# A change to a kernel

A Trainium2 kernel in Tile. Each change is traced through the code before it is run; then its result is given, and at the end why.

## The inputs

From the reference program:

~~~python
D_MODEL = 1024
BATCH = 1
SEQ = 1024
DEPTH = 2
GRID_W = 64
CTX_LEN = 256
N_EVEN = (DEPTH + 1) // 2
N_ODD = DEPTH // 2
LRU_W = D_MODEL // 2
LRU_HEADS = 8
LRU_HD = LRU_W // LRU_HEADS
LRU_C = 8.0
CONV_W = 4
CONV_LEFT = 2
FFT_W = D_MODEL - LRU_W
FFT_GROUPS = 8
FFT_GD = FFT_W // FFT_GROUPS
AB_IN = 2 * LRU_W + FFT_W
NA_HEADS = 16
NA_HD = D_MODEL // NA_HEADS
NA_KH = 8
NA_KW = 16
FFN_HIDDEN = -(-8 * D_MODEL // (3 * 256)) * 256
EPS = 1e-6
kernel_name = 'hybrid_rglru_fnet_natten_dit_block'
_drawn_inputs = setup_inputs
def setup_inputs(seed: int = 0) -> dict:
    key = jax.random.key(seed)
    ks = jax.random.split(key, 25)
    D, F = D_MODEL, FFN_HIDDEN
    u = jax.random.uniform(ks[20], (N_EVEN, 2, LRU_W), jnp.float32, minval=0.9, maxval=0.999)
    a0 = u ** (1.0 / LRU_C)
    return {
        'x': _normal(ks[0], (BATCH, SEQ, D), 1.0),
        'c': _normal(ks[1], (BATCH, D), 1.0),
        'ctx': _normal(ks[2], (BATCH, CTX_LEN, D), 1.0),
        'c_ctx': _normal(ks[3], (D,), 1.0),
        'w_mod': _normal(ks[4], (DEPTH, D, 6 * D), 0.5 * D ** -0.5),
        'b_mod': _normal(ks[5], (DEPTH, 6 * D), 0.02),
        'g_pre_mix': 1.0 + _normal(ks[6], (DEPTH, D), 0.02),
        'g_post_mix': 1.0 + _normal(ks[7], (DEPTH, D), 0.02),
        'g_pre_ffn': 1.0 + _normal(ks[8], (DEPTH, D), 0.02),
        'g_post_ffn': 1.0 + _normal(ks[9], (DEPTH, D), 0.02),
        'w_ffn_gate': _normal(ks[10], (DEPTH, D, F), D ** -0.5),
        'w_ffn_up': _normal(ks[11], (DEPTH, D, F), D ** -0.5),
        'w_ffn_down': _normal(ks[12], (DEPTH, F, D), F ** -0.5),
        'w_in_ab': _normal(ks[13], (N_EVEN, D, AB_IN), D ** -0.5),
        'conv_w': _normal(ks[14], (N_EVEN, CONV_W, LRU_W), CONV_W ** -0.5),
        'conv_b': _normal(ks[15], (N_EVEN, LRU_W), 0.02),
        'lru_w_a': _normal(ks[16], (N_EVEN, 2, LRU_HEADS, LRU_HD, LRU_HD), LRU_HD ** -0.5),
        'lru_b_a': _normal(ks[17], (N_EVEN, 2, LRU_W), 0.02),
        'lru_w_i': _normal(ks[18], (N_EVEN, 2, LRU_HEADS, LRU_HD, LRU_HD), LRU_HD ** -0.5),
        'lru_b_i': _normal(ks[19], (N_EVEN, 2, LRU_W), 0.02),
        'lru_lam': jnp.log(a0) - jnp.log1p(-a0),
        'w_out_ab': _normal(ks[21], (N_EVEN, LRU_W + FFT_W, D), (LRU_W + FFT_W) ** -0.5),
        'w_qkv_na': _normal(ks[22], (N_ODD, D, 3 * D), D ** -0.5),
        'rpb_na': _normal(ks[23], (N_ODD, NA_HEADS, 2 * NA_KH - 1, 2 * NA_KW - 1), 0.1),
        'w_out_na': _normal(ks[24], (N_ODD, D, D), D ** -0.5),
    }
def setup_inputs(seed=0):
    import zlib
    import numpy as np
    out = dict(_drawn_inputs(seed))
    spreads = {}
    factors = {'g_pre_mix': 6.827,
     'g_post_mix': 6.564,
     'g_pre_ffn': 5.192,
     'g_post_ffn': 7.08,
     'lru_b_a': 8.0,
     'lru_b_i': 8.0,
     'rpb_na': 8.0}
    for name, (base, spread) in spreads.items():
        noise = np.random.default_rng([zlib.crc32(name.encode()), seed]).standard_normal(out[name].shape)
        drawn = base * np.exp(spread * noise) if base else spread * noise
        out[name] = __import__('jax').numpy.asarray(drawn.astype(out[name].dtype))
    for name, factor in factors.items():
        out[name] = (out[name] * factor).astype(out[name].dtype)
    return out
~~~

## The kernel

This version passes the check below. Parts that the changes do not touch are left out, as marked.

~~~python
from contextlib import ExitStack
import numpy as np
import concourse.bass as bass
import concourse.tile as tile
from concourse import mybir
F32 = mybir.dt.float32
F32R = mybir.dt.float32r
BF16 = mybir.dt.bfloat16
AF = mybir.ActivationFunctionType
ALU = mybir.AluOpType
PSUM = bass.MemoryType.PSUM
DRAM = bass.MemoryType.DRAM
P = 128
D = 1024
T = 1024
L = 256
TT = T + L
KD = D // P
NF = 22
HEADS = 16
EPS = 1e-6
# ... lines 22 to 27 stand in the diff
ASIDE = ("qd", "kd", "bias")
NU = 28
DW = 4
DS = (1, 2, 1, 1)
DUS = (1, 2, 2, 1)
DU = 1
DH = 2
NR = 4
# ... lines 36 to 56 left out
class Ahead:
    def __init__(self, loads, depth, ready=None):
        self.loads, self.depth, self.ready, self.got, self.at, self.done = list(loads), depth, ready, [], 0, 0
    def take(self):
        self.at += 1
        return self[self.at - 1]
# ... lines 63 to 70 left out
    def load(self, n):
        while len(self.got) < min(n, len(self.loads)):
            self.got.append(self.loads[len(self.got)]())
    def run(self, n):
        for i in range(self.at, self.at + n):
# ... lines 76 to 82 left out
class Blocks:
    def __init__(self, kern, l, i=1, row=None):
        self.kern, self.l, self.i, self.u, self.kept = kern, l, i, {}, []
        self.row = row or kern.row
# ... lines 87 to 90 left out
    def turned(self, xs, k):
        kern = self.kern
        ps = kern.t(kern.pp, [P, 512], F32, "g")
        for q, x in enumerate(xs):
# ... lines 95 to 102 left out
    def first(self, rows):
        for k in range(4):
            self.first_of(rows, k)
    def first_of(self, rows, k):
        kern = self.kern
        nc = kern.nc
        xs = [rows[m] for m in range(4)]
        r = kern.row()
        c11, b21 = r[:, :512], r[:, 512:]
        self.kept.append((c11, b21))
        ps = self.turned(xs, k)
        scale, bias = self.vectors(k)
        u = self.unit("B11", k)
        nc.scalar.activation(c11, ps, AF.Copy, scale=scale)
# ... lines 117 to 121 left out
    def second(self, rows):
        for k in range(4):
            self.second_of(rows, k)
    def second_of(self, rows, k):
        kern = self.kern
        xs = [rows[m] for m in range(4, 8)]
# ... lines 128 to 134 left out
        ps = self.turned(xs, k)
        self.modulated(ps, k, b12)
        c11, b21 = self.kept[k]
        r1, r2, r3, r4 = (kern.t(kern.yp, [P, 512], F32, "y", bufs=kern.ny) for _ in range(4))
        kern.nc.vector.scalar_tensor_tensor(r1, ps, self.vectors(k)[0], c11, op0=ALU.mult, op1=sub)
# ... lines 140 to 146 left out
class Weights:
    def __init__(self, kern, l, cx):
        self.kern, self.l, self.at, self.extra, self.apart = kern, l, 0 if cx else 512, None, {}
    def tile(self, tag, n, dt=F32R):
        return self.kern.t(self.apart.get(tag, self.kern.uw), [P, 2, n], dt, tag)
# ... lines 152 to 155 left out
        self.raw = [kern.t(pool if n in EX else kern.uw, [P, 1024], F32, n) for n in ("rg", "ru")]
        for i in range(2):
            kern.nc.sync.dma_start(out=self.raw[i], in_=kern.a["w_gu"][self.l, f, i])
    def sums(self):
        rg, ru = self.raw
        h1, h2 = slice(0, 512), slice(512, 1024)
# ... lines 162 to 176 left out
    def up(self):
        u, b = self.tile("up", 1024), self.at
# ... lines 179 to 184 left out
        self.raw = [kern.t(kern.uw, [P, 1024], F32, n) for n in ("rg", "ru")]
        for i in range(2):
            kern.nc.sync.dma_start(out=self.raw[i], in_=kern.a["w_qk"][8 * i + j])
class PostNorm:
# ... lines 189 to 196 left out
    def done(self, i, half, c, y=None):
# ... lines 198 to 200 left out
        g = self.gains[1 if m < 0 else 0][:, 512 * half:512 * half + 512]
# ... lines 202 to 210 left out
        st = kern.t(kern.small, [P, 1], F32, "ss", bufs=8)
        nc.gpsimd.tensor_tensor(st, ss[:, 0:1], ss[:, 1:2], op=ALU.add)
        r = kern.rstd_of(st)
        x1, x2 = (x[:, 512 * h:512 * h + 512] for h in (1 - half, half))
# ... lines 215 to 224 left out
class Kernel:
    def __init__(self, ctx, tc, a, out, dbg=None, stage=99):
        self.ctx, self.tc, self.nc, self.a, self.out = ctx, tc, tc.nc, a, out
# ... lines 228 to 231 left out
    def pool(self, name, bufs=1, space=None, side=None, stack=None):
# ... lines 233 to 239 left out
        return (stack or self.ctx).enter_context(self.tc.tile_pool(**kw))
    def t(self, pool, shape, dt=F32, tag=None, bufs=None):
        self.uid += 1
        kw = {"name": f"{tag}_{self.uid}", "tag": tag}
        if bufs is not None:
            kw["bufs"] = bufs
        return pool.tile(list(shape), dt, **kw)
    def open_w(self):
        st = self.w_stack = ExitStack()
# ... lines 249 to 259 left out
    def split(self, src, hi, lo, eng="act"):
# ... lines 261 to 263 left out
        self.spl.append((i, j))
    def before(self, first, then):
        info = mybir.DependencyInfo(mybir.DependencyClass.NoSync, mybir.DependencyReason.DATA)
        self.tc.add_manual_dep(then.ins, first.ins.name, info, reason="issue order")
    def wunit(self, src):
        raw = self.t(self.wraw, [P, 1024], F32, "wr")
# ... lines 270 to 274 left out
        raw = self.raw()
        self.nc.sync.dma_start(out=raw, in_=src)
        return lambda: self.halves(raw, unit)
    def halves(self, raw, unit=None):
# ... lines 279 to 285 left out
        nc.tensor.matmul(ps, lhs[0], rhs[0], start=start, stop=False)
        nc.tensor.matmul(ps, lhs[0], rhs[1], start=False, stop=False)
        nc.tensor.matmul(ps, lhs[1], rhs[0], start=False, stop=stop)
# ... lines 289 to 294 left out
    def open_mraw(self, n=3):
        self.mraw_stack = ExitStack()
        self.mraw = self.pool("mraw", bufs=n, side="left", stack=self.mraw_stack)
    def setup(self):
# ... lines 299 to 304 left out
        self.cc = self.t(cp, [P, KD, 2], F32, "cc")
        nc.sync.dma_start(out=self.cc, in_=a["cc"])
        self.gpre = self.t(cp, [P, 2, 2, KD], F32, "gpre")
        nc.sync.dma_start(out=self.gpre, in_=a["gpre"])
        self.ones = self.t(cp, [P, 2, 32], F32, "ones")
        nc.vector.memset(self.ones, 0.0)
        for w in range(2):
            nc.vector.memset(self.ones[:, w, w:w + 1], 1.0)
# ... lines 313 to 316 left out
        self.sil = self.t(cp, [P, KD, 32], F32, "sil")
        nc.vector.memset(self.sil, 0.0)
        nc.scalar.activation(self.sil[:, :, 0:2], self.cc, AF.Silu)
        self.mt = [self.t(cp, [P, 6, 2, KD], F32, f"mt{l}") for l in range(2)]
        self.G = [[self.t(cp, [P, 2, KD], F32, f"G{l}{i}") for i in range(2)] for l in range(2)]
        self.junk = self.t(cp, [P, D], BF16, "junk")
        self.modp = self.pool("modp", side="left")
        self.open_mraw()
        self.open_w()
        self.dram = self.pool("dram", space=DRAM)
        self.x1 = {m: self.t(self.dram, [P, D], F32, f"x1_{m}") for m in range(-2, 8)}
        self.x2 = {m: self.t(self.dram, [P, D], F32, f"x2_{m}") for m in range(-2, 8)}
        self.x3 = {m: self.t(self.dram, [P, D], F32, f"x3_{m}") for m in range(8)}
        self.mg = {}
    def mod_load(self, l, g, k, j):
        c = 2048 * g + 512 * j
# ... lines 333 to 351 stand in the diff
        st = {"acc": {}}
        def add_up(j, ks):
            for k in ks:
# ... lines 355 to 361 stand in the diff
                        nc.vector.tensor_scalar(acc, raw, s, None, op0=ALU.mult)
                    else:
                        nc.vector.scalar_tensor_tensor(acc, raw, s, acc, op0=ALU.mult, op1=ALU.add)
# ... lines 365 to 370 stand in the diff
        def step(j, h):
            if h == 0 and j > 0:
                sum_up(j - 1)
            add_up(j, range(4 * h, 4 * h + 4))
        def last():
            sum_up(3)
            st["mr"] = self.mod_row(l, g, st["ps"])
        return ([lambda j=j, h=h: step(j, h) for j in range(4) for h in range(2)]
                + [last, lambda: self.mod_finish(l, g, st["mr"], pp, tag)])
    def mod_row(self, l, g, ps):
        nc, a = self.nc, self.a
        bias = self.t(self.mraw, [P, 512], F32, "mraw")
        nc.sync.dma_start(out=bias, in_=a["bmod"][l, g])
        mr = self.t(self.modp, [P, 512], F32, f"mg{max(g, 1)}")
        nc.vector.tensor_tensor(mr, ps, bias, op=ALU.add)
        return mr
    def mod_finish(self, l, g, mr, pp, tag):
        nc, a = self.nc, self.a
        tp = self.t(pp, [P, 4, P], F32, tag)
        for s in range(4):
            nc.tensor.transpose(tp[:, s, :], mr[:, s * P:(s + 1) * P], self.ident)
        src = tp.rearrange("p s (v kk r) -> p v kk s r", v=2, kk=2)
        for w in range(2):
            for v in range(2):
                nc.vector.tensor_copy(self.mt[l][:, 2 * g + v, w, :].rearrange("p (kk s) -> p kk s", kk=2), src[:, v, :, :, w])
        if g == 0 or g == 2:
            i, vs = (0, 1) if g == 0 else (1, 4)
            for w in range(2):
                nc.vector.scalar_tensor_tensor(self.G[l][i][:, w, :], self.mt[l][:, vs, w, :], 1.0, self.gpre[:, l, i, :],
                                               op0=ALU.add, op1=ALU.mult)
        if g > 0:
            gp = self.t(self.mraw, [P, 512], F32, "mraw")
            nc.sync.dma_start(out=gp, in_=a["gpost"][l])
            nc.vector.tensor_tensor(mr, mr, gp, op=ALU.mult)
            self.mg[l, g] = mr
    def gain_rows(self, l, g, w, pool, pp, tag):
# ... lines 407 to 409 left out
        for h in range(2):
            j = h + (0 if g == 1 else 2)
            ps = self.t(pp, [P, 512], F32, tag)
            nc.tensor.matmul(ps, self.sel[32 * j:32 * j + 2, w, :], mg[32 * j:32 * j + 2, :], start=True, stop=True,
                             tile_position=(32 * j, 0))
# ... lines 415 to 432 left out
    def mixer(self):
# ... lines 434 to 445 left out
        def load_x(m):
            xt[m] = self.t(sp, [P, D], F32, f"x{m}")
            nc.sync.dma_start(out=xt[m], in_=a["ctx"][(m + 2) * P:(m + 3) * P, :] if m < 0 else a["x"][m * P:(m + 1) * P, :])
        mrp = self.pool("mraw0", bufs=10, side="left", stack=sstack)
        segs = ((0, L, (-2, -1), 1), (L, 512, (0, 1, 2, 3), 0), (L + 512, 512, (4, 5, 6, 7), 0))
        for k in range(KD):
            for s in range(3):
                hT[k, s] = self.t(hpool, [P, 2, segs[s][1]], F32R, f"h{k}_{s}")
        def unit(k, s):
            _, n, ms, w = segs[s]
            ps = self.t(tp, [P, 512], F32, "t")
            for i, m in enumerate(ms):
                nc.tensor.transpose(ps[:, i * P:(i + 1) * P], xt[m][:, k * P:(k + 1) * P], self.ident)
            u = hT[k, s]
            self.modulate_split(ps, 0, 0, k, ((0, n, w),), (hfp, "hf"), u[:, 0], u[:, 1])
        def quarter(q):
            st = {}
            def step(r):
                if r == 0:
# ... lines 465 to 477 stand in the diff
                pt = self.t(tp, [P, 4, P], F32, "t")
                for i in range(4):
                    nc.tensor.matmul(pt[:, i, :], mr[:, i * P:(i + 1) * P], self.sel[:, :, 0:64], start=True, stop=True)
                src = pt.rearrange("p (v i) (w r) -> p v i w r", v=2, w=2)
                c = slice(2 * q, 2 * q + 2)
                for w in range(2):
                    nc.vector.tensor_copy(self.mt[0][:, 0:2, w, c], src[:, :, :, w, 0])
# ... lines 485 to 494 left out
        first = (0, 4)
# ... lines 496 to 498 left out
        raw = self.t(self.wraw, [P, 1024], F32, "wr")
# ... lines 500 to 502 left out
        w0.append(self.wunit(a["w_ug"][4]))
        early = {i: [self.t(z0p, [P, 512], F32, "z", bufs=4) for _ in range(2)] for i in first}
        def early_mm(k, s, which=(0, 1)):
            u, n = hT[k, s], segs[s][1]
            for x in which:
                w = w0[x]
                self.mm3(early[first[x]][s][:, :n], (w[:, 0, k * P:(k + 1) * P], w[:, 1, k * P:(k + 1) * P]),
                         (u[:, 0], u[:, 1]), k == 0, k == KD - 1)
# ... lines 511 to 514 left out
        for q in range(4):
# ... lines 516 to 527 left out
            else:
# ... lines 529 to 532 left out
                for z, c in enumerate(cur):
# ... lines 534 to 536 left out
        for i in first:
            early[i].append(self.t(z0p, [P, 512], F32, "m", bufs=2))
        for k in range(KD):
            if k + 2 < KD:
                unit(k + 2, 2)
            early_mm(k, 2, (0,))
        for k in range(KD):
            early_mm(k, 2, (1,))
        sstack.close()
        self.mraw_stack.close()
        z0stack.close()
        zp = self.pool("ps_z", bufs=6, space=PSUM, stack=ps_stack)
# ... lines 549 to 555 stand in the diff
        lam = self.t(ep, [P, 8], F32, "lam")
        nc.sync.dma_start(out=lam, in_=a["lam"])
        lb = self.t(ep, [P, 2, 2, 4], F32, "lb")
        nc.sync.dma_start(out=lb, in_=a["lrub"])
        cw = self.t(ep, [P, 5, 4], F32, "cw")
        nc.sync.dma_start(out=cw, in_=a["convp"])
        e8 = self.t(ep, [P, 8], F32, "e8")
        nc.vector.memset(e8, float(np.e))
# ... lines 564 to 585 left out
        def evac(ps, dst, at):
            with tc.high_priority(HIPRI):
                for s, o in enumerate(at):
                    nc.scalar.activation(dst[:, o:o + segs[s][1]], ps[s][:, :segs[s][1]], AF.Copy)
        def in_proj(i):
# ... lines 591 to 594 left out
            out = [self.t(zp, [P, 512], F32, "z") for _ in range(3)]
            for k in range(KD):
                lhs = (w[:, 0, k * P:(k + 1) * P], w[:, 1, k * P:(k + 1) * P])
                st, sp_ = k == 0, k == KD - 1
# ... lines 599 to 606 left out
        def lru_in(ct):
# ... lines 608 to 627 left out
            for o, n in CH:
                u = self.t(lp, [P, 2, n], F32R, f"us{n}", bufs=2 if n == 512 else 1)
                self.split(uc[:, o:o + n], u[:, 0, :n], u[:, 1, :n])
                us.append(u)
        def lru_unit(ct, d):
            uc, us, gw = ucs[ct], uss[ct], gws[ct]
            if d == 0:
                rx[ct] = self.t(rxp, [P, TT], F32, f"rx{ct}")
            r = rx[ct]
            col = d * 4 + ct
            rg = self.t(lp, [P, TT], F32, "gt0")
            ig = self.t(lp, [P, TT], F32, "gt1")
            sq = self.t(lp, [P, TT], F32, "sq", bufs=1)
            for ci in range(3):
                o, n = CH[ci]
                u = us[ci]
                for q, gt in enumerate((rg, ig)):
# ... lines 645 to 651 left out
            nc.vector.tensor_tensor(ig, ig, uc[:, :TT], op=ALU.mult)
# ... lines 653 to 656 left out
            else:
                for o, n, init in ((0, L, 0.0), (L, T, sq[:, 0:1])):
# ... lines 659 to 663 left out
        gd = [self.t(self.dram, [P, TT], F32, f"gd{ct}") for ct in range(4)]
        def gate_tile(ct):
# ... lines 666 to 668 left out
            nc.sync.dma_start(out=gd[ct], in_=g[:, :TT])
        def gate_mul(ct):
            g = self.t(lp, [P, TT], F32, "gt0")
            nc.sync.dma_start(out=g[:, :TT], in_=gd[ct])
            nc.scalar.activation(g[:, :TT], g[:, :TT], AF.Gelu_apprx_tanh)
            nc.vector.tensor_tensor(rx[ct], rx[ct], g[:, :TT], op=ALU.mult)
        fz = []
        def fourier_in(j):
# ... lines 677 to 680 left out
            for s, o in enumerate((0, 256, 768)):
# ... lines 682 to 687 left out
            fz.append(z)
# ... lines 689 to 714 left out
        fp = self.pool("four", side="right", stack=fstack)
        ab, abc, er = [], [], []
        for q in range(2):
            ab.append(self.t(fp, [P, 4, 640], F32R, f"ab{q}"))
            abc.append(self.t(fp, [P, 2, 640], F32R, f"abc{q}"))
            er.append(self.t(fp, [1, 384], F32R, f"er{q}"))
# ... lines 721 to 764 left out
        for j in range(4):
# ... lines 766 to 769 left out
            for o, f in runs:
                for i in range(4):
                    for p, q in ((0, 0), (0, 1), (1, 0)):
                        ops.append((ab[p][:, i, o:o + P], tabs[f + "x"][q][:, i, :]))
                if f == "c":
                    for p in range(2):
                        ops.append((er[p][:, o:o + P], altr))
                for i in range(2):
                    for p, q in ((0, 0), (0, 1), (1, 0)):
                        opc.append((abc[p][:, i, o:o + P], tabs[f + "c_"][q][:, i, :]))
            for n, (l, r) in enumerate(ops):
                nc.tensor.matmul(px, l, r, start=(n == 0), stop=(n == len(ops) - 1))
            for n, (l, r) in enumerate(opc):
# ... lines 783 to 799 left out
            yf.append(y)
# ... lines 801 to 813 left out
    def tok_block(self, ntile, nk, act, post, mid=None, fillers=(), start=0, every=1, order=None, apart=0, then=None):
        us = Ahead([lambda k=k, half=half: act(k, half) for half in range(2) for k in range(nk)], self.du)
        def mm(ps, i, j, w):
            u = us[j][i // 4]
            c = slice(i % 4 * P, i % 4 * P + P)
            k = j % nk
            self.mm3(ps, (u[:, 0, c], u[:, 1, c]), (w[:, 0], w[:, 1]), k == 0, k == nk - 1)
        for half in range(2):
            if half == 1:
# ... lines 823 to 825 left out
            last = apart if half and order else 0
            tag = "g" if half and ntile == 4 and last < nk and not fillers else "d"
            ps = {}
            for j in range(half * nk, half * nk + nk - last):
                w = self.ws.take()
                for i in order or range(ntile):
                    if j == half * nk:
                        ps[i] = self.t(self.pp, [P, 512], F32, tag if i < 4 else "g")
# ... lines 834 to 849 left out
    def out_proj0(self, store, mid_last, cxp, then):
        nc, a = self.nc, self.a
        gg = [self.gain_rows(0, 1, w, self.yp, self.pp, "g") for w in range(2)]
        last = {}
# ... lines 854 to 870 left out
        for bi, ms in enumerate((BLOCKS[0], BLOCKS[1] + CTX)):
# ... lines 872 to 907 left out
        st = self.main_stack = ExitStack()
        self.pp = self.pool("ps_main", bufs=4, space=PSUM, stack=st)
# ... lines 910 to 917 left out
        st = self.y_stack = ExitStack()
# ... lines 919 to 947 left out
    def ffn_up(self, l, W, T, hd, cx=None, fillers=()):
        nc, pp = self.nc, self.pp
        st = ExitStack()
# ... lines 951 to 955 left out
        def prod(w, x, tag):
            ps = self.t(pp, [P, 512], F32, tag)
            u, at = W.u[w]
# ... lines 959 to 963 left out
        def plain(w1, w2):
            ps = self.t(pp, [P, 512], F32, "d")
            for k in range(KD):
                u, at = W.u[w2 if k // 4 else w1]
# ... lines 968 to 1044 left out
    def ffn_down(self, l, blocks, hd, src, store, gg, fillers=((), ()), start=(0, 0), every=(1, 1), between=None):
# ... lines 1046 to 1057 left out
        for b, ms in enumerate(blocks):
            if b and between:
                between()
            def act(k, half, b=b, ms=ms):
                u = [self.unit()]
                with self.tc.issue_after(self.last[0].ins) if b + half + k == 0 else ExitStack():
                    self.split(h[NF // 2 * (2 * b + half) + k // 2][:, k % 2], u[0][:, 0], u[0][:, 1])
                if len(ms) > 4:
                    u.append(self.unit())
                    self.split(hc[nc4 * half + k // 4][:, k % 4 * L:k % 4 * L + L], u[1][:, 0, :L], u[1][:, 1, :L])
# ... lines 1068 to 1070 left out
    def ffn_down1(self, l, hd, src, store):
        nc, pp = self.nc, self.pp
        st = ExitStack()
# ... lines 1074 to 1090 left out
        sums = {1: ((0, 0), (0, 1), (0, 0)), 2: ((0, 0), (1, 1), (0, 0)), 3: ((1, 0), (1, 0), (0, 0)), 4: ((0, 1), (1, 1), (0, 1))}
        def ahead(n):
            p, k = divmod(n, K)
# ... lines 1094 to 1096 left out
        def xload(n):
            p, k = divmod(n, K)
# ... lines 1099 to 1101 left out
        def wsplit(n):
            p, k = divmod(n, K)
            _, r, c = prods[p]
# ... lines 1105 to 1107 left out
        with self.tc.high_priority(HP):
            ahead(0)
            xs.load(DX[0])
            if HS:
# ... lines 1112 to 1114 left out
                for last, n, i in zip(self.last, MD, zip(*self.spl)):
                    for j in i[:n]:
                        self.before(j, last)
# ... lines 1118 to 1141 left out
        def mm(ps, i, u, v, k):
            c = slice(i * P, i * P + P)
            self.mm3(ps, (u[:, 0, c], u[:, 1, c]), (v[:, 0], v[:, 1]), k == 0, k == K - 1)
        for p in range(7):
            ps = [self.t(pp, [P, 512], F32, "dg"[p % 2]) for _ in range(4)]
# ... lines 1147 to 1151 left out
            for k in range(K):
                ahead(n0 + k)
                if n0 + k == 2:
                    gg.append(self.gain_rows(l, 2, 0, cp, pp, "g"))
# ... lines 1156 to 1162 left out
                else:
                    kept.append((u, v))
            for i in range(4):
                for z, (u, v) in enumerate(kept):
# ... lines 1167 to 1170 left out
    def value_loads(self, unit, s1):
# ... lines 1172 to 1199 left out
        sums = [lambda f=f, k=k: f(k) for f in (sum1, sum2, sum4, sum3) for k in range(4)]
        last = [lambda r=r, c=c, k=k: self.wload(src(r, c, k), unit) for r, c in ((1, 1), (0, 0), (1, 0)) for k in range(4)]
        return plain + sums + last
    def values_of(self, vp, tb, rows, cx):
        nc, pp = self.nc, self.pp
# ... lines 1205 to 1207 left out
        def put(m, half, c):
# ... lines 1209 to 1212 left out
            nc.sync.dma_start(out=self.vd[:, m + 2, half].rearrange("p z c -> p (z c)"), in_=c)
        def mm(ps, u, w, start, stop):
            for i, p in enumerate(ps):
                c = slice(i * P, i * P + P)
                self.mm3(p, (u[:, 0, c], u[:, 1, c]), (w[:, 0], w[:, 1]), start, stop)
        def banks(tag, n=4):
            return [self.t(pp, [P, 512], F32, tag) for _ in range(n)]
        def context(c):
            g = banks("g", 2)
            for k in range(KD):
                mm(g, cx[k], self.ws.take(), k == 0, k == KD - 1)
            for i, m in enumerate(CTX):
                put(m, c, g[i])
        context(1)
        for r in range(2):
            d = banks("d")
            for k in range(4):
                mm(d, tb.u[("B11", "B21")[r], k], self.ws.take(), k == 0, k == 3)
            if r == 0:
                for i in range(4):
                    nc.scalar.activation(p1[i], d[i], AF.Copy)
                tb.second(rows)
# ... lines 1235 to 1238 left out
        def product(tag, name):
            ps = banks(tag)
            for k in range(4):
                mm(ps, tb.u[name, k], self.ws.take(), k == 0, k == 3)
            return enumerate(ps)
        pool = nc.gpsimd.tensor_tensor
        for i, ps in product("g", "T1"):
            nc.scalar.activation(p5[i], ps, AF.Copy)
        u4 = [self.t(self.yp, [P, 512], F32, "y", bufs=self.ny) for _ in range(4)]
        for i, ps in product("d", "T2"):
            dve(p1[i], ps, p1[i], op=add)
            pool(u4[i], p1[i], p5[i], op=add)
        for i, ps in product("g", "B22"):
            dve(u4[i], ps, u4[i], op=add)
            put(4 + i, 0, u4[i])
        for i, ps in product("d", "T3"):
# ... lines 1255 to 1257 left out
        for i, ps in product("g", "T4"):
# ... lines 1259 to 1261 left out
    def queries_and_keys(self, W, T, cx):
        nc, pp = self.nc, self.pp
        st = ExitStack()
        tp = self.pool("qt", side="left", stack=st)
# ... lines 1266 to 1273 left out
        def prod(w, x, tag):
            ps = self.t(pp, [P, 512], F32, tag)
            u, at = W.u[w]
            for k in range(4):
                c = slice(at + k * P, at + k * P + P)
# ... lines 1279 to 1281 left out
        for j in range(8):
            q, kt = self.qd[j], self.kd[j]
# ... lines 1284 to 1308 left out
            put(hb, 1.0, kt[:, :, L + 512:])
            ps = prod("A22", "T4", "g")
            dve(ua, ps, ua, op=add)
            put(ua, 1.0, kt[:, :, L:L + 512])
            ps = self.t(pp, [P, 512], F32, "d")
            for k in range(KD):
                u, at = W.u["A22" if k // 4 else "A21"]
                c = slice(at + k % 4 * P, at + k % 4 * P + P)
                self.mm3(ps[:, :L], (u[:, 0, c], u[:, 1, c]), (cx[k][:, 0], cx[k][:, 1]), k == 0, k == KD - 1)
            put(ps[:, :L], 1.0, kt[:, :, 0:L])
# ... lines 1319 to 1321 left out
    def attention(self):
        nc, a = self.nc, self.a
        st = ExitStack()
        def pin(i):
            self.tc.keep_in_program_order(i)
            return i
# ... lines 1328 to 1333 left out
        size = {"qd": 2, "kd": 2, "vd": 2, "s": SBUFS}
        pools = {n: self.pool(n, bufs=size.get(n, 1), side="right" if n in ASIDE else "left", stack=st) for n in ORDER.split()}
        ptp, vd, bp, sp, kd, qd = (pools[n] for n in ("pt", "vd", "bias", "s", "kd", "qd"))
        bint = [self.t(bp, [P, 896], F32, f"bi{i}") for i in range(2)]
        bedge = [self.t(bp, [P, 512], F32, f"be{e}") for e in range(2)]
        for b in bint:
            nc.gpsimd.memset(b[:, 0:256], 0.0)
            nc.gpsimd.memset(b[:, 640:896], 0.0)
        nc.gpsimd.memset(bedge[0][:, 256:512], 0.0)
        nc.gpsimd.memset(bedge[1][:, 0:256], 0.0)
# ... lines 1344 to 1394 stand in the diff
            bias = bedge[0] if i == 0 else bedge[1] if i == 7 else bi[:, 256:896] if i % 2 == 0 else bi[:, 0:640]
            s = self.t(sp, [P, 640], F32, "s")
            mx = self.t(self.small, [P, 1], F32, "mx", bufs=8)
            sm = self.t(self.small, [P, 1], F32, "sm", bufs=8)
            pin(nc.vector.tensor_tensor_reduce(out=s[:, :w], in0=ps, in1=bias[:, :w], op0=ALU.add, op1=ALU.min, scale=-1.0,
                                               scalar=3e38, accum_out=mx))
            live[n] = (s[:, :w], mx, sm, nl)
        def exp_of(n):
            s, mx, sm, _ = live[n]
            pin(nc.scalar.activation(s, s, AF.Exp, scale=-1.0, bias=mx, accum_out=sm))
        def inverse_of(n):
            sm = live[n][2]
            pin(nc.vector.reciprocal(sm, sm))
        def normal_of(n):
# ... lines 1409 to 1416 stand in the diff
            cx = [nl, nl + P] if half == 0 else [0, P]
            loc = [q * P + (L if half else 0) for q in range(nl // P)]
            if half == 0 and nl == 384:
                order, i0 = loc[0:1] + cx + loc[1:], 0
            else:
                order, i0 = cx + loc, 1
            nt = len(order)
            for q, o in enumerate(order):
                pin(nc.tensor.transpose(tp[:, q, :], s[:, o:o + P], self.ident))
            live["t", n] = tp[:, :nt, :], pt[:, i0:i0 + nt, half * P:half * P + P]
        def high_of(n):
            tp, dst = live.pop(("t", n))
            if n % 4:
                pin(nc.vector.tensor_copy(dst, tp))
            else:
                pin(nc.scalar.activation(dst, tp, AF.Copy))
        def sums_of(t):
# ... lines 1434 to 1445 stand in the diff
                return
# ... lines 1447 to 1455 stand in the diff
                return
            h = t // 2
# ... lines 1458 to 1472 stand in the diff
                    if len(tok) == 3:
                        halves[tok[0]](2 * q + (tok[2] == "o"))
                    else:
                        pairs[tok[0]](q)
        self.dump("o0", self.oT[0])
        self.dump("o7", self.oT[7])
        st.close()
    def out_proj1(self, src, store, mid_last, then):
        gg = [self.gain_rows(1, 1, 0, self.yp, self.pp, "g")]
        self.ws = Ahead(self.wrows(self.a["w_out1"], 0, 8) * 2, DW, DS[2])
        for bi, ms in enumerate(BLOCKS):
            units = {}
            def act(k, half, ms=ms, units=units):
# ... lines 1486 to 1490 left out
            self.tok_block(len(ms), 8, act, PostNorm(self, ms, gg, src, store, FAST),
                           mid_last if bi else None, order=bi and range(4), apart=8, then=bi and then)
    def run(self):
# ... lines 1494 to 1502 left out
        cx, rows = [], {}
        def normed(m, apart=False):
            x = rows[m]
            if apart:
                rows[m] = self.row()
            self.norm_scale(x, rows[m])
        def first0():
# ... lines 1510 to 1512 left out
            tb.first(rows)
# ... lines 1514 to 1517 left out
        def ctx0():
            for m in CTX:
                self.norm_scale(rows[m], rows[m])
            for k in range(KD):
                ps = self.t(self.pp, [P, 512], F32, "g")
                for z, m in enumerate(CTX):
                    nc.tensor.transpose(ps[:, z * P:(z + 1) * P], rows[m][:, k * P:(k + 1) * P], self.ident)
                u = self.t(cp, [P, 2, L], F32R, f"cx{k}")
                self.modulate_split(ps, 0, 1, k, ((0, L, 1),), (self.yp, "y"), u[:, 0], u[:, 1])
                cx.append(u)
        def store1(m, x):
            nc.sync.dma_start(out=self.x1[m], in_=x)
            rows[m] = x
        tb = Blocks(self, 0)
        W = Weights(self, 0, True)
# ... lines 1533 to 1537 left out
        tb.second(rows)
        self.y_stack.close()
        hd = [self.t(self.dram, [P, 2, T], F32, f"hd{i}") for i in range(NF // 2)]
        hd += [self.t(self.dram, [P, 4 * L], F32, f"hc{i}") for i in range((NF + 3) // 4)]
        self.open_mraw(2)
        mods = [f for g in range(3) for f in self.mod_steps_dve(1, g, self.pp, "g", (0, 1) if g == 0 else (0,))]
        self.ffn_up(0, W, tb, hd, cx, mods[:10])
# ... lines 1545 to 1551 left out
        self.open_mraw()
        gg = [self.gain_rows(0, 2, w, gp, self.pp, "g") for w in range(2)]
# ... lines 1554 to 1556 left out
        rows.clear()
# ... lines 1558 to 1560 left out
        self.kd = [self.t(self.dram, [P, 2, TT], F32, f"kd{j}") for j in range(8)]
        def store2(m, x):
            nc.sync.dma_start(out=self.x2[m], in_=x)
            if m >= 4:
                rows[m] = self.row()
                self.norm_scale(x, rows[m])
        def between():
# ... lines 1568 to 1571 left out
            vp["u"] = self.pool("vu", bufs=4, side="right", stack=vst)
# ... lines 1573 to 1580 left out
        tb = Blocks(self, 1, 0, vrow)
# ... lines 1582 to 1584 left out
        self.ffn_down(0, (BLOCKS[0] + CTX, BLOCKS[1]), hd, x1, store2, gg,
                      (mods[10:], self.turn_steps(tb, rows, x2, cx, vp)), (0, TS), (2, 1), between)
# ... lines 1587 to 1591 left out
        self.values_of(vp, tb, rows, cx)
# ... lines 1593 to 1599 left out
        W = Pairs(self, 1, True)
# ... lines 1601 to 1607 left out
        self.queries_and_keys(W, tb, cx)
# ... lines 1609 to 1617 left out
        tb = Blocks(self, 1)
        W = Weights(self, 1, False)
        rows.clear()
        def mid2():
# ... lines 1622 to 1624 left out
            tb.first(rows)
# ... lines 1626 to 1631 left out
        def store3(m, x):
            getattr(nc, STQ).dma_start(out=self.x3[m], in_=x)
            rows[m] = x
# ... lines 1635 to 1639 left out
        tb.second(rows)
# ... lines 1641 to 1644 left out
        self.ffn_up(1, W, tb, hd, None)
# ... lines 1646 to 1652 left out
def dft_tables():
    def cs(n, rows, cols, scale):
        m = (np.arange(rows)[:, None] * np.arange(cols)[None, :]) % n
# ... lines 1656 to 1658 left out
    cc, sc = cs(256, 256, 256, 1.0 / 128.0)
# ... lines 1660 to 1664 left out
    return cx, sx, cc, sc, xd
def fourier_order():
    return [(g, j, True) for g in range(8) for j in range(33)] + [(g, j, False) for g in range(8) for j in range(1, 32)]
def prep(x, c, ctx, c_ctx, w_mod, b_mod, g_pre_mix, g_post_mix, g_pre_ffn, g_post_ffn, w_ffn_gate, w_ffn_up, w_ffn_down,
# ... lines 1669 to 1671 left out
    x, ctx = np.asarray(x)[0], np.asarray(ctx)[0]
    o["x"], o["ctx"] = x, ctx
    o["xcm"] = x.reshape(16, 64, D).transpose(1, 0, 2).reshape(T, D)
    o["cc"] = np.stack([np.asarray(c)[0], np.asarray(c_ctx)]).reshape(2, KD, P).transpose(2, 1, 0)
# ... lines 1676 to 1687 left out
    o["gpre"] = np.stack([np.asarray(g_pre_mix), np.asarray(g_pre_ffn)], 1).reshape(2, 2, KD, P).transpose(3, 0, 1, 2)
# ... lines 1689 to 1694 left out
    def mtiles(w):
        n = w.shape[1] // P
        return w.reshape(KD, P, n, P).transpose(2, 1, 0, 3).reshape(n, P, KD * P)
# ... lines 1698 to 1705 left out
    for q, w in enumerate((np.asarray(lru_w_a)[0], np.asarray(lru_w_i)[0])):
# ... lines 1707 to 1719 left out
    for r, (g, j, cosine) in enumerate(order):
# ... lines 1721 to 1724 left out
        wa.append(i0 if cosine else i1)
        wb.append(i1 if cosine else i0)
# ... lines 1727 to 1729 left out
    gu = np.stack([np.asarray(w_ffn_gate), np.asarray(w_ffn_up)], 1).reshape(2, 2, KD, P, NF, P)
# ... lines 1731 to 1736 left out
    o["bias_i"], o["bias_e"] = bias_tables(np.asarray(rpb_na)[0])
    return {k: np.ascontiguousarray(v) for k, v in o.items()}
def bias_tables(rpb):
# ... lines 1740 to 1743 left out
    def table(c0, k0, nk):
        c = c0 + np.arange(8)
        kc = k0 + np.arange(nk)
        cs = np.clip(c - 8, 0, 48)
        colok = (kc[None, :] >= cs[:, None]) & (kc[None, :] < cs[:, None] + 16)
        dc = np.clip(kc[None, :] - c[:, None] + 15, 0, 30)
# ... lines 1750 to 1769 left out
~~~

## The check

Each version is built for the chip and then run in the instruction-level simulator with its race detector on. The run must end, and the outputs must be finite and agree with the reference within bounds. A version can fail by a data race, a semaphore race, a deadlock, NaN or inf, wrong values, a read of memory that it has not written, or a refusal by the build. The simulator fills memory that was never written with NaN and refuses most reads of bytes that still belong to an earlier tile. Tile gives a tile its slot at its first write; tiles of one tag take their slots in the order in which the code first writes them, while other ready work may be reordered; a deadlock over slots is found when the kernel is built.

## Change 1, to the kernel above

~~~diff
--- before.py
+++ after.py
@@ -22,6 +22,7 @@
 NEG = -1e30
 SEQ = 'C1o N1o S0 R0e R0o T2e H2e T2o H2o E0e E0o C0e N0e V3 A3'
 PREP = 1
+EDGES_FIRST = (0, 3, 1, 2)
 HIPRI = 600
 SBUFS = 6
 ORDER = 'kd qd bias s vd pt'
@@ -333,19 +334,20 @@
         raw = self.t(self.mraw, [P, 512], F32, "mraw")
         self.nc.sync.dma_start(out=raw, in_=self.a["w_mod"][l, k * P:(k + 1) * P, c:c + 512])
         return raw
+    def four(self, ps, pairs, start, stop):
+        for j in (3, 0, 1, 2):
+            w, r = pairs[j]
+            self.tc.keep_in_program_order(self.nc.tensor.matmul(ps[32 * j:32 * j + 32, :], w, r, start=start, stop=stop,
+                                                                tile_position=(0, 32 * j)))
     def mod_steps(self, l, g, pp, tag):
         nc = self.nc
         st = {}
         def step(k):
             if k == 0:
                 st["ps"] = self.t(pp, [P, 512], F32, tag)
-            ps = st["ps"]
-            for j in range(4):
-                raw = self.mod_load(l, g, k, j)
-                nc.tensor.matmul(ps[32 * j:32 * j + 32, :], self.sil[:, k, :], raw, start=(k == 0), stop=(k == KD - 1),
-                                 tile_position=(0, 32 * j))
+            self.four(st["ps"], [(self.sil[:, k, :], self.mod_load(l, g, k, j)) for j in range(4)], k == 0, k == KD - 1)
             if k == KD - 1:
-                self.mod_finish(l, g, self.mod_row(l, g, ps), pp, tag)
+                self.mod_finish(l, g, self.mod_row(l, g, st["ps"]), pp, tag)
         return [lambda k=k: step(k) for k in range(KD)]
     def mod_steps_dve(self, l, g, pp, tag, rows):
         nc = self.nc
@@ -355,7 +357,7 @@
                 raw = self.mod_load(l, g, k, j)
                 for w in rows:
                     if k == 0:
-                        st["acc"][j, w] = self.t(self.mraw, [P, 512], F32, "acc", bufs=2)
+                        st["acc"][j, w] = self.t(self.mraw, [P, 512], F32, "acc", bufs=2 if len(rows) > 1 else 4)
                     acc = st["acc"][j, w]
                     s = self.sil[:, k, w:w + 1]
                     if k == 0:
@@ -365,6 +367,10 @@
         def sum_up(j):
             if j == 0:
                 st["ps"] = self.t(pp, [P, 512], F32, tag)
+            if len(rows) == 1:
+                if j == 3:
+                    self.four(st["ps"], [(self.ones[:, rows[0], :], st["acc"][i, rows[0]]) for i in range(4)], True, True)
+                return
             for w in rows:
                 nc.tensor.matmul(st["ps"][32 * j:32 * j + 32, :], self.ones[:, w, :], st["acc"][j, w], start=(w == rows[0]),
                                  stop=(w == rows[-1]), tile_position=(0, 32 * j))
@@ -465,13 +471,13 @@
                     st["ps"] = self.t(z0p, [P, 512], F32, "m", bufs=2)
                     b = st["b"] = self.t(self.mraw, [P, 512], F32, "mraw")
                     nc.sync.dma_start(out=b, in_=a["bmod0"][:, q, :])
-                for j in range(4):
-                    k = 4 * r + j
+                todo = []
+                for k in range(4 * r, 4 * r + 4):
                     raw = self.t(mrp, [P, 512], F32, "mraw")
                     src = a["w_mod"][0, k * P:(k + 1) * P, 0:2048].rearrange("p (v c) -> p v c", v=2)
                     nc.sync.dma_start(out=raw.rearrange("p (v c) -> p v c", v=2), in_=src[:, :, 256 * q:256 * q + 256])
-                    nc.tensor.matmul(st["ps"][32 * j:32 * j + 32, :], self.sil[:, k, :], raw, start=(r == 0), stop=(r == 1),
-                                     tile_position=(0, 32 * j))
+                    todo.append((self.sil[:, k, :], raw))
+                self.four(st["ps"], todo, r == 0, r == 1)
             def finish():
                 mr = self.t(sp, [P, 512], F32, "mq")
                 nc.vector.tensor_tensor(mr, st["ps"], st["b"], op=ALU.add)
@@ -549,7 +555,7 @@
         self.ystack = ExitStack()
         rxp = self.pool("rx", side="left", stack=self.ystack)
         xtp = self.pool("xt", bufs=4, side="left", stack=self.ystack)
-        self.open_mraw()
+        self.open_mraw(5)
         tstack = ExitStack()
         lp = self.pool("lru", bufs=2, side="left", stack=tstack)
         ep = self.pool("lrup", side="left", stack=tstack)
@@ -1344,51 +1350,54 @@
         sc = self.t(sps, [P, 1536], F32, "s")
         pts = []
         for i in range(4):
-            p = self.t(ptp, [P, 6, 256], F32, f"pt{i}")
-            nc.gpsimd.memset(p[:, 0, 128:256], 0.0)
-            nc.gpsimd.memset(p[:, 5, 0:128], 0.0)
-            pts.append(p)
+            pts.append(self.t(ptp, [P, 6, 256], F32, f"pt{i}"))
         vus = {}
         def prep(h):
             j, hd = h // 2, h % 2
             own = slice(64 * hd, 64 * hd + 64)
             oth = slice(64 - 64 * hd, 128 - 64 * hd)
             kt = self.t(kd, [P, TT], F32, "kd")
+            kc = self.t(kd, [P, L], F32, "kc")
             qt = self.t(qd, [P, 2, T], F32, "qd")
             for e in range(2):
                 nc.sync.dma_start(out=kt[64 * e:64 * e + 64, :], in_=self.kd[j][own, e, :])
                 nc.sync.dma_start(out=qt[64 * e:64 * e + 64, :, :], in_=self.qd[j][own, :, :])
-            kt, qt = kt.bitcast(F32R), qt.bitcast(F32R)
+            nc.sync.dma_start(out=kc[64:128, :], in_=self.kd[j][own, 0, 0:L])
+            kt, kc, qt = kt.bitcast(F32R), kc.bitcast(F32R), qt.bitcast(F32R)
             bi = bint[h % 2]
             nc.sync.dma_start(out=bi[:, 256:640], in_=a["bias_i"][h])
-            nc.sync.dma_start(out=bedge[0][:, 0:256], in_=a["bias_e"][h, 0])
             if hd == 0:
                 vu = vus[j] = self.t(vd, [P, 10, 128], F32, "vd")
                 nc.sync.dma_start(out=vu, in_=self.vd[:, :, j // 4, j % 4, :])
-            return kt, qt, bi
+            return kt, kc, qt, bi
+        def edges(h):
+            for e in range(2):
+                nc.sync.dma_start(out=bedge[e][:, 256 * e:256 * e + 256], in_=a["bias_e"][h, e])
+        def place(n):
+            h, i = divmod(n, 8)
+            return h, 2 * EDGES_FIRST[i // 2] + i % 2
         heads = {}
         def scores(n):
-            h, i = divmod(n, 8)
-            kt, qt, _ = heads[h]
-            def local(i, at):
-                ta, tb = max(i - 1, 0), min(i + 1, 7)
+            h, i = place(n)
+            kt, kc, qt, _ = heads[h]
+            def local(e):
+                ta, tb = max(i + e - 1, 0), min(i + e + 1, 7)
                 nl = (tb - ta + 1) * P
-                at = at - nl if at == 512 else at
-                for q in range(2):
-                    pin(nc.tensor.matmul(sc[:, at:at + nl], qt[:, q, i * P:(i + 1) * P], kt[:, L + ta * P:L + ta * P + nl],
-                                     start=(q == 0), stop=(q == 1)))
-            local(i, 512)
-            for e in range(2):
-                for q in range(2):
-                    pin(nc.tensor.matmul(sc[:, 512 + L * e:512 + L * e + L], qt[:, q, (i + e) * P:(i + e + 1) * P], kt[:, 0:L],
-                                     start=(q == 0), stop=(q == 1)))
-            local(i + 1, 1024)
+                at = 1024 if e else 512 - nl
+                return e, at, L + ta * P, nl
+            def ctx(e):
+                return e, 512 + L * e, 0, L
+            for e, at, k, n_ in (local(0), ctx(0), ctx(1), local(1)):
+                pin(nc.tensor.matmul(sc[:, at:at + n_], qt[:, 0, (i + e) * P:(i + e + 1) * P], kt[:, k:k + n_],
+                                     start=(e, k) != (1, 0), stop=False))
+            for low, (e, at, k, n_) in ((0, local(0)), (1, ctx(0)), (1, ctx(1)), (0, local(1))):
+                r = slice(64 * low, 64 * low + 64)
+                pin(nc.tensor.matmul(sc[:, at:at + n_], qt[r, 1, (i + e) * P:(i + e + 1) * P], (kc if low else kt)[r, k:k + n_],
+                                     start=False, stop=(e, k) != (0, 0), tile_position=(64 * low, 0)))
         live, pos = {}, {}
         def max_of(n):
-            h, i = divmod(n, 8)
-            if i == 7:
-                nc.sync.dma_start(out=bedge[1][:, 256:512], in_=a["bias_e"][h, 1])
-            bi = heads[h][2]
+            h, i = place(n)
+            bi = heads[h][3]
             nl = 2 * P if i in (0, 7) else 3 * P
             w = nl + L
             ps = sc[:, 512 - nl:512 + L] if i % 2 == 0 else sc[:, 768:1024 + nl]
@@ -1409,8 +1418,7 @@
             s, _, sm, nl = live[n]
             pin(nc.gpsimd.tensor_tensor(s, s, sm.to_broadcast([P, nl + L]), op=ALU.mult))
         def turn(n):
-            h, i = divmod(n, 8)
-            pb, half = divmod(i, 2)
+            half = n % 2
             pt = pts[n // 2 % 4]
             s, _, _, nl = live.pop(n)
             tp = self.t(tps, [P, 5, P], F32, "pt")
@@ -1434,12 +1442,15 @@
             h = t // 2
             vu, out = vus[h // 2], []
             for e in range(2):
-                pb = t % 2 * 2 + e
-                idx = [q for q in range(6) if not (pb == 0 and q == 0) and not (pb == 3 and q == 5)]
+                at = t % 2 * 2 + e
+                pb = EDGES_FIRST[at]
                 vt = {0: 2 * pb + 1, 1: 0, 2: 1, 3: 2 * pb + 2, 4: 2 * pb + 3, 5: 2 * pb + 4}
+                cols = {0: slice(0, P), 5: slice(P, 256)}
                 c = h % 2 * 64
-                out.append([(vu[:, vt[q], c:c + 64], pts[pb][:, q, :]) for q in idx])
-            return [(e, l[n], n == 0, n == len(l) - 1) for n in range(max(map(len, out))) for e, l in enumerate(out) if n < len(l)]
+                out.append([(vu[:, vt[q], c:c + 64], pts[at][:, q, cols.get(q, slice(0, 256))], cols.get(q, slice(0, 256)))
+                            for q in (1, 2, 3, 4, 0, 5) if (pb, q) not in ((0, 0), (3, 5))])
+            m = len(out[0])
+            return [(e, out[e][n], n == 0, n == m - 1) for n in range(m) for e in range(2)]
         def values(p):
             t, part = (p - 1) // 2, (p - 1) % 2
             if t < 0 or t >= 2 * HEADS:
@@ -1447,9 +1458,9 @@
             if part == 0:
                 pos[t] = self.t(ops, [P, 256], F32, "o")
             todo = sums_of(t)
-            m = len(todo) // 2 // 2 * 2
-            for e, (v, pr), first, last in todo[m:] if part else todo[:m]:
-                pin(nc.tensor.matmul(pos[t][64 * e:64 * e + 64, :], v, pr, start=first, stop=last, tile_position=(0, 64 * e)))
+            m = len(todo) // 4 * 2
+            for e, (v, pr, c), first, last in todo[m:] if part else todo[:m]:
+                pin(nc.tensor.matmul(pos[t][64 * e:64 * e + 64, c], v, pr, start=first, stop=last, tile_position=(0, 64 * e)))
         def move(p):
             t, part = (p - 1) // 2, (p - 1) % 2
             if part == 0 or t < 0 or t >= 2 * HEADS:
@@ -1458,15 +1469,18 @@
             own = slice(64 * (h % 2), 64 * (h % 2) + 64)
             po = pos.pop(t)
             for e in range(2):
-                c = 512 * (t % 2) + 256 * e
+                c = 256 * EDGES_FIRST[t % 2 * 2 + e]
                 pin(nc.scalar.activation(self.oT[h // 2][own, c:c + 256], po[64 * e:64 * e + 64, :], AF.Copy))
         N = 4 * HEADS
         heads[0] = prep(0)
+        edges(0)
         halves = {"R": max_of, "E": exp_of, "C": inverse_of, "N": normal_of, "T": turn, "H": high_of}
         pairs = {"S": lambda p: scores(2 * p), "V": values, "A": move}
         for p in range(N + 5):
             if p < N and p % 4 == PREP and p // 4 + 1 < HEADS:
                 heads[p // 4 + 1] = prep(p // 4 + 1)
+            if p < N and p % 4 == 2 and p // 4 + 1 < HEADS:
+                edges(p // 4 + 1)
             for tok in SEQ.split():
                 q = p - int(tok[1])
                 if 0 <= q < N + (tok[0] in "VA"):
~~~

### Trace

1. The hunks in order.
- `EDGES_FIRST = (0, 3, 1, 2)` is a new constant for the order of query-tile pairs within a head.
- `four` issues four column-tiled matmuls in order 3, 0, 1, 2, pinned. `mod_steps` now makes four `mod_load` tiles (tag "mraw") before any matmul.
- `mod_steps_dve`: tag "acc" gets 4 slots with one row, and `sum_up` issues everything at j == 3.
- `quarter`: four raws from `mrp`, then `four`.
- `self.open_mraw(5)` in the mixer instead of 3.
- Attention: the memsets of `pt` go; new tile `kc`; `edges` loads both `bedge` tiles; `place` maps n to i; `scores` uses K=64 row tiles and new start/stop flags.
- `sums_of`, `values` and `move`: column slices, reordered slots and permuted output columns.

2. Does `four` deadlock over slots? The matmul of j=3 is pinned first, so all four raws must be live at once. With 3 slots raw 3 would wait for raw 0, whose reader is pinned behind raw 3's reader. In the mixer the pool now has 5 slots: raws 0..3 take four, and the next step's raw 0 takes the fifth. Its raw 1 waits for a raw of the previous step, whose matmuls depend on nothing later. At k=7 the `bias` tile takes one slot and is read by one VectorE add. The callers of `mod_steps` are left out; the printed pool raised to 5 is the one opened after the first layer's quarters.

3. `quarter`: `mrp` has `bufs=10`, so two steps of four raws fit. Step r=0 gives `todo[j]` k=j, and r=1 gives k=4+j; column tile j takes the same k as before. start on r==0 clears only quadrant j, since the Trainium skill's PSUM page makes a zero region one bank by the written quadrants. Order 3, 0, 1, 2 therefore cannot clear a neighbour's bits.

4. `mod_steps_dve`, one row: acc 0..3 are made at k==0 of j=0..3 and all live until `last` calls `sum_up(3)`. Four accs in four slots: the fourth never waits for the first. The next g's acc 0 is written after that `last` in code order, and waits only for the four matmuls. The PSUM tile is named in `sum_up(0)` but first written at j==3, so it holds no slot meanwhile. Could tag "acc" be asked for with 2 and 4 slots in one pool? Each g gives 8+2 = 10 functions; `mods[:10]` is the two-row g=0 under `open_mraw(2)`, and `mods[10:]` run after a new `self.open_mraw()`. With two rows the old loop stands: 2 slots, summed at each j.
`self.ones[:, 0, :]` is [128,32] with a 1 in column 0, giving the same row as the old matmul.

5. `kc`: who writes it? `kc[64:128, :]` receives `self.kd[j][own, 0, 0:L]`, 64 rows by 256. The only read is `(kc if low else kt)[r, k:k + n_]` with r = 64:128 and k=0, n_=256. Rows 0..63 are never read. For low=0, r = 0:64 reads `kt` rows holding part 0, at k ≥ 256.
The values: the first pass over 128 rows gives q_hi·(k_hi + k_lo). The second gives q_lo·k_hi over 64 rows; `qt` holds both parts in both halves. Only q_lo·k_lo drops out, a term of second order in the split, as `mm3` also leaves out.

6. Accumulation bits in `sc` (1536 fp32, three banks). For i=2: local(0) at 128..511 in bank 0, ctx(0) 512..767 and ctx(1) 768..1023 in bank 1, local(1) 1024..1407 in bank 2. For i=0, local(0) is 256..511; for i=6, local(1) is 1024..1279. start is false only for ctx(1). Does it add to old scores? ctx(0)'s start clears all of bank 1 on all four quadrants just before, so ctx(1) finds clear bits and overwrites. The second pass has start=False everywhere and adds. stop is false for ctx(0), true for ctx(1) at the end; the skill's PSUM page gives stop no effect.

7. Do different row tiles meet in one bank? The same page says two 64-row tiles must not write one bank together. Second pass: row 0 to bank 0, row 64 to bank 1 twice, row 0 to bank 2. Each bank gets one 64-row tile. The earlier full-height matmuls occupy every row group, so they share rows with both tiles; TensorE matmuls start and complete in program order. The next `scores` full matmuls wait for the readers of `sc`. Operands start at partition 64 with `tile_position=(64, 0)`, which agree.

8. Bias timing. `place`: n%8 = 0,1 give i=0,1; 2,3 give 6,7; 4,5 give 2,3; 6,7 give 4,5. `bedge` is read at i=0 and i=7, in iterations p%4 = 0 and 1. `edges(0)` runs before the loop; `edges(p//4+1)` at p%4 == 2 follows both reads and precedes the next head at p%4 == 0. The written columns 0:256 and 256:512 are the complements of the memset zeros. `heads[h][3]` is `bi` in the new 4-tuple. i=6 takes `bi[:, 256:896]`, width 640 = 384+256.

9. Are the unwritten parts of `pt` read? Half 0 with nl=384 writes slots 0..4 in columns 0:128; half 1 with nl=384 writes 1..5 in 128:256; nl=256 writes 1..4. Left unwritten: slot 0 columns 128:256, slot 5 columns 0:128, all of slot 0 for pb=0 and slot 5 for pb=3. `cols` reads slot 0 as 0:128 and slot 5 as 128:256, and the filter drops (0,0) and (3,5). Every read has a writer.

10. `sums_of` pairs: t even has pb 0 and 3, five entries each; t odd has pb 1 and 2, six each. So `m = len(out[0])` fits both. Slot 1 comes first over all 256 columns with start, setting the bits before partial columns add. `len(todo)//4*2` is 4 of 10, or 6 of 12, even cuts. `pts[at]` with at = t%2*2+e matches `pts[n // 2 % 4]`; `vt` uses pb: pb=3 gives slots 0,3,4 = rows 7,8,9, inside ten. `move` puts t=0, e=1 at column 768, where pb=3 belongs.
The last head's final pair is turned two iterations later, and V follows at three, so values still trail their writes.

11. Space: "mraw" grows 4 KiB in the mixer, "acc" 4 KiB in the `ffn_down` fillers, `kc` 2 KiB in attention. The totals lie in left-out lines and cannot be formed.

12. Forecast: no printed line leads to a failure. The riskiest new access is ctx(1)'s write without start in bank 1, closed by ctx(0)'s start clearing the whole bank just before; next is pinned `four`, closed in the mixer by `open_mraw(5)`. What remains is space and the unseen callers of `mod_steps`. A pass is expected.

Verdict before the run: it passes the check (chance of passing: 80 in 100).

### Result

The version passed the check. It also gave the right result on a Trainium2 chip.

## Why change 1 passed

A near version failed with a data race:

~~~text
PsumBankConflict: PSUM bank conflict (core 0): PE WRITE(s_2534_13935) and the earlier PE WRITE(s_2534_13935) both use PSUM bank 1, partitions 0-31, and nothing orders them: the earlier instruction is PE instruction #7576 and engine PE is only synchronized with PE instructions through #7546. PSUM collision: two Tensor Engine matmuls from different row tiles (stationary operands at SBUF partitions 64 and 0, tiling mode 64x128) write the same PSUM bank quadrant (partitions 0-127 and 0-127) without ordering. The PE array runs different row tiles of one tiling mode concurrently; on trn2 this is NRT error 1004 (PSUM_COLLISION) at 4 or more fp32 columns per matmul and silently wrong sums at 1-2 col [cut]
~~~

From that version to this one (the hunks that bear on the fault; 2 others are left out):

~~~diff
--- before.py
+++ after.py
@@ -1357,11 +1357,12 @@
             own = slice(64 * hd, 64 * hd + 64)
             oth = slice(64 - 64 * hd, 128 - 64 * hd)
-            kt = self.t(kd, [P, 2, TT], F32, "kd")
+            kt = self.t(kd, [P, TT], F32, "kd")
+            kc = self.t(kd, [P, L], F32, "kc")
             qt = self.t(qd, [P, 2, T], F32, "qd")
             for e in range(2):
-                nc.sync.dma_start(out=kt[64 * e:64 * e + 64, 0, :], in_=self.kd[j][own, e, :])
+                nc.sync.dma_start(out=kt[64 * e:64 * e + 64, :], in_=self.kd[j][own, e, :])
                 nc.sync.dma_start(out=qt[64 * e:64 * e + 64, :, :], in_=self.qd[j][own, :, :])
-            nc.sync.dma_start(out=kt[64:128, 1, :], in_=self.kd[j][own, 0, :])
-            kt, qt = kt.bitcast(F32R), qt.bitcast(F32R)
+            nc.sync.dma_start(out=kc[64:128, :], in_=self.kd[j][own, 0, 0:L])
+            kt, kc, qt = kt.bitcast(F32R), kc.bitcast(F32R), qt.bitcast(F32R)
             bi = bint[h % 2]
             nc.sync.dma_start(out=bi[:, 256:640], in_=a["bias_i"][h])
@@ -1388,14 +1389,14 @@
                 return e, 512 + L * e, 0, L
             for e, at, k, n_ in (local(0), ctx(0), ctx(1), local(1)):
-                pin(nc.tensor.matmul(sc[:, at:at + n_], qt[:, 0, (i + e) * P:(i + e + 1) * P], kt[:, 0, k:k + n_],
+                pin(nc.tensor.matmul(sc[:, at:at + n_], qt[:, 0, (i + e) * P:(i + e + 1) * P], kt[:, k:k + n_],
                                      start=(e, k) != (1, 0), stop=False))
-            for e, at, k, n_ in (local(0), ctx(1), local(1), ctx(0)):
-                r = slice(64 * e, 64 * e + 64)
-                pin(nc.tensor.matmul(sc[:, at:at + n_], qt[r, 1, (i + e) * P:(i + e + 1) * P], kt[r, e, k:k + n_],
-                                     start=False, stop=(e, k) != (1, 0), tile_position=(64 * e, 0)))
+            for low, (e, at, k, n_) in ((0, local(0)), (1, ctx(0)), (1, ctx(1)), (0, local(1))):
+                r = slice(64 * low, 64 * low + 64)
+                pin(nc.tensor.matmul(sc[:, at:at + n_], qt[r, 1, (i + e) * P:(i + e + 1) * P], (kc if low else kt)[r, k:k + n_],
+                                     start=False, stop=(e, k) != (0, 0), tile_position=(64 * low, 0)))
         live, pos = {}, {}
         def max_of(n):
             h, i = place(n)
-            bi = heads[h][2]
+            bi = heads[h][3]
             nl = 2 * P if i in (0, 7) else 3 * P
             w = nl + L
~~~

The easiest place to break was the 64-row second pass of `scores`. Its four matmuls write three PSUM banks, and both context results, columns 512..767 and 768..1023, lie in bank 1.

The line `for low, (e, at, k, n_) in ((0, local(0)), (1, ctx(0)), (1, ctx(1)), (0, local(1)))` ties the row tile to the bank: row 64 for both context products in bank 1, row 0 for banks 0 and 2. No two row tiles share a bank. `kc[64:128, :]` makes this possible by putting part 0 of the context keys at partition 64, where `kt` holds part 1.

The near version took the row from `e`: `tile_position=(64 * e, 0)`. There `ctx(1)` ran at row 64 and `ctx(0)` later at row 0, both into bank 1. The message gives bank 1, stationary operands at partitions 64 and 0, tiling mode 64x128; that fits this pair alone within the pass. `pin` fixes issue order, but the array runs different row tiles concurrently, so that did not order the writes. The rule stands in both the message and the Trainium skill's PSUM page.

The second pass adds safely because `ctx(0)` clears bank 1's bits before `ctx(1)` writes it without start.

The trace in hindsight. The forecast was right. Step 7 decided it: it asks whether different row tiles meet in one bank and closes with row 0 to bank 0, row 64 to bank 1 twice, row 0 to bank 2, which the near version's failure confirms as the real risk. 

Step 12 named `ctx(1)`'s write without start as riskiest; the run nearby broke on step 7's point instead.

Step 11's totals and step 2's callers of `mod_steps` rested on left-out lines. The build and the pass settle that space suffices and that those callers do not deadlock. The chip run separately settles that the result is right there.

To carry over. When K=64 matmuls are placed on different row tiles, list each one's row tile and PSUM bank, and check that no two row tiles of one tiling mode write the same bank and quadrant without a wait or an explicit drain between them; issue order alone does not separate them.
